# A change to a kernel

A Trainium2 kernel in raw Bass. Each change is traced through the code before it is run; then its result is given, and at the end why.

## The inputs

From the reference program:

~~~python
D_MODEL = 2048
BATCH = 1
SEQ = 512
DEPTH = 1
EXPAND = 2
D_MIX = EXPAND * D_MODEL
W_CONV = D_MIX // 2
W_ATTN = D_MIX - W_CONV
HEAD_DIM = 128
N_HEADS = W_ATTN // HEAD_DIM
CONV_WIDTH = 31
Q_BLOCK = 128
LN_EPS = 1e-5
DN_ALPHA = (2.0 * DEPTH) ** 0.25
DN_BETA = (8.0 * DEPTH) ** -0.25
SPLIT_SIZES = (
    W_CONV,
    W_CONV,
    W_CONV,
    W_ATTN,
    W_ATTN,
    W_ATTN,
    N_HEADS,
    W_ATTN,
)
D_IN = sum(SPLIT_SIZES)
kernel_name = "hybrid_conformer_conv_fox_attn_deepnorm"
_drawn_inputs = setup_inputs
def setup_inputs(seed: int = 0) -> dict:
    key = jax.random.key(seed)
    ks = jax.random.split(key, 12)
    x = jax.random.normal(ks[0], (BATCH, SEQ, D_MODEL), jnp.float32)
    w_in = jax.random.normal(ks[1], (D_MODEL, D_IN), jnp.float32) * D_MODEL ** -0.5
    b_small = 0.02 * jax.random.normal(ks[2], (D_IN,), jnp.float32)
    b_forget = 2.0 + 2.0 * jax.random.uniform(ks[3], (N_HEADS,), jnp.float32)
    f_off = sum(SPLIT_SIZES[:6])
    b_in = b_small.at[f_off:f_off + N_HEADS].set(b_forget)
    w_dw = jax.random.normal(ks[4], (CONV_WIDTH, W_CONV), jnp.float32) * CONV_WIDTH ** -0.5
    b_dw = 0.02 * jax.random.normal(ks[5], (W_CONV,), jnp.float32)
    g_conv_norm = 1.0 + 0.05 * jax.random.normal(ks[6], (W_CONV,), jnp.float32)
    b_conv_norm = 0.02 * jax.random.normal(ks[7], (W_CONV,), jnp.float32)
    w_out = jax.random.normal(ks[8], (D_MIX, D_MODEL), jnp.float32) * (D_MIX ** -0.5) * DN_BETA
    b_out = 0.02 * jax.random.normal(ks[9], (D_MODEL,), jnp.float32)
    g_post = 1.0 + 0.05 * jax.random.normal(ks[10], (D_MODEL,), jnp.float32)
    b_post = 0.02 * jax.random.normal(ks[11], (D_MODEL,), jnp.float32)
    return {"x": x, "w_in": w_in, "b_in": b_in, "w_dw": w_dw, "b_dw": b_dw,
            "g_conv_norm": g_conv_norm, "b_conv_norm": b_conv_norm,
            "w_out": w_out, "b_out": b_out, "g_post": g_post, "b_post": b_post}
def setup_inputs(seed=0):
    import zlib
    import numpy as np
    out = dict(_drawn_inputs(seed))
    spreads = {}
    factors = {'b_dw': 8.0, 'g_conv_norm': 7.41, 'b_conv_norm': 28.145, 'b_out': 3.336, 'b_post': 2.912}
    for name, (base, spread) in spreads.items():
        noise = np.random.default_rng([zlib.crc32(name.encode()), seed]).standard_normal(out[name].shape)
        drawn = base * np.exp(spread * noise) if base else spread * noise
        out[name] = __import__('jax').numpy.asarray(drawn.astype(out[name].dtype))
    for name, factor in factors.items():
        out[name] = (out[name] * factor).astype(out[name].dtype)
    return out
~~~

## The kernel

This version passes the check below. Parts that the changes do not touch are left out, as marked.

~~~python
import math
from contextlib import ExitStack
import concourse.bass as bass
from concourse import mybir
F32 = mybir.dt.float32
F32R = mybir.dt.float32r
ACT = mybir.ActivationFunctionType
ALU = mybir.AluOpType
P = 128
SEQ = 512
D = 2048
KT = D // P
HALF = KT // 2
NT = SEQ // P
HEADS = D // P
# ... lines 16 to 20 left out
TOK = SEQ // 2
VAL, GLU, GATE_C, Q, K, V, GATE_A = range(7)
F_COL = 6 * D
# ... lines 24 to 28 left out
UNITS = 7 * GROUPS
RING = 7
B11, B12, B22, SUM, B21 = range(5)
SOURCE = {1: B11, 2: B21, 3: B22, 4: SUM, 5: SUM, 6: SUM, 7: B12}
SLOTS = 3
R1, R1_ODD, R2, R5, U_BANK, BANK_A, BANK_B, BANK_C = range(8)
# ... lines 35 to 65 left out
def col_of(kind, i):
    return (F_COL + HEADS if kind == GATE_A else kind * D) + P * i
def parity(g):
    return 16 * (g // 2 + 1)
def build(nc, x, w_in, b_in, w_dw, b_dw, g_cn, b_cn, w_out, b_out, g_post, b_post, out, scratch):
    attn_dram = nc.dram_tensor("attn_rows_dram", (HEADS, P, SEQ), F32).ap()
    conv_dram = nc.dram_tensor("conv_rows_dram", (HEADS, P, SEQ), F32).ap()
    z_dram = nc.dram_tensor("gate_rows_dram", (HEADS, P, SEQ), F32).ap()
    ctx = ExitStack()
    with ctx:
        def sb(name, shape, dt=F32, where=ctx):
            return where.enter_context(nc.sbuf_tensor(name, shape, dt))
        def sem(name):
            return ctx.enter_context(nc.semaphore(name))
# ... lines 80 to 94 left out
        sb("xh_01", [P, 2, HALF, TOK], F32, over)
        x22 = sb("x22", [P, 2, 1024], F32, over)
        sb("xh_34", [P, 2, HALF, TOK], F32, over)
        x12 = sb("x12", [P, 2, 1024], F32, over)
        x21 = sb("x21", [P, 2, 1024], F32, over)
        sb("xl_01", [P, 2, HALF, TOK], F32, over)
        dw_rows = sb("dw_rows", [P, D], F32, over)
        over.close()
        xh = sb("xh", [P, 7, HALF, TOK], F32R)
        xl = sb("xl", [P, 7, HALF, TOK], F32R)
        whl = sb("whl", [P, SLOTS, 2, 1024], F32R)
# ... lines 106 to 117 left out
        x11 = sb("x11", [P, 2, 1024], F32, over)
        sb("parts_rest", [P, 2 * PT_LEN - 2048], F32, over)
        f_w = sb("f_w", [P, 4, HALF, F_WIDE], F32R, over)
        f_raw = sb("f_raw", [P, 2, HALF, HEADS], F32, over)
        f_sum = sb("f_sum", [P, HALF, HEADS], F32, over)
        sb("probs_rest", [P, 2 * SEQ + PR_AT[NT] - 4 * HALF * F_WIDE - 3 * HALF * HEADS], F32, over)
        xs1 = sb("xs1", [P, 2, 1024], F32, over)
# ... lines 125 to 130 left out
        cin = sb("cin", [P, 4, SEQ], F32, over)
        sq_sum = sb("sq_sum", [P, SEQ], F32, over)
        th_z = sb("th_z", [P, 2, SEQ], F32, over)
        mean = sb("mean", [P, SEQ], F32, over)
# ... lines 135 to 147 left out
        p1 = sb("p1", [P, TOK])
        p5 = sb("p5", [P, TOK])
        nu1 = sb("nu1", [P, TOK])
        c_tiles = sb("c_tiles", [P, 2, SEQ])
        csum = sb("csum", [P, SEQ])
        ident = sb("ident", [P, P])
# ... lines 154 to 172 left out
        ps = ctx.enter_context(nc.psum_tensor("ps", [P, 8, SEQ], F32))
        qh, ql, kh, kl = (parts[:, SEQ * n:SEQ * (n + 1)] for n in range(4))
        pth, ptl = parts[:, 0:PT_LEN], parts[:, PT_LEN:]
        rows = c_tiles[:, 1, 0:2 * P]
# ... lines 177 to 179 left out
        x_rows_of = {0: x11, 1: x12, 3: xs1, 4: x21, 6: x12, 5: x11, 2: x22}
# ... lines 181 to 200 left out
        def end_w(q, low):
            if q < 4:
                return (wl_last if low else wh_last)[:, q, :]
            if q < 7:
                return whl[:, (UNITS + E0 + q - 7) % SLOTS, low, :]
            return wx[:, low, :]
# ... lines 207 to 210 left out
        x_loaded = {q: [sem(f"x{q}_loaded{h}") for h in range(2)] for q in ("11", "12", "21", "22")}
        f_loaded, rows_loaded, fbias_loaded, dw_loaded = (sem("f_loaded"), sem("rows_loaded"), sem("fbias_loaded"),
                                                          sem("dw_loaded"))
        block_in = {block: [sem(f"{name}_in{p}") for p in range(2)]
                    for block, name in ((B11, "b11"), (B12, "b12"), (B22, "b22"), (B21, "b21"))}
        t3_in, t4_in = [sem(f"t3_in{p}") for p in range(2)], [sem(f"t4_in{p}") for p in range(2)]
# ... lines 217 to 223 stand in the diff
        c_loaded, z_loaded = [sem(f"c_loaded{n}") for n in range(4)], [sem(f"z_loaded{n}") for n in range(8)]
        bcast_loaded, res_loaded, stored = sem("bcast_loaded"), sem("res_loaded"), sem("stored")
        const_done, vec_const = sem("const_done"), sem("vec_const")
        xt_turned, ns1_done, s2_done, s3_done, s4_done = (sem("xt_turned"), sem("ns1_done"), sem("s2_done"),
                                                          sem("s3_done"), sem("s4_done"))
        xh_done, xl_done = sem("xh_done"), sem("xl_done")
        cols_turned, cols_done, taps_turned, taps_done = (sem("cols_turned"), sem("cols_done"), sem("taps_turned"),
# ... lines 231 to 233 left out
        high_done, low_done, unit_done = sem("high_done"), sem("low_done"), sem("unit_done")
        t1_done, t2_done = sem("t1_done"), sem("t2_done")
# ... lines 236 to 242 left out
        p_turned, pth_done, ptl_done, pv_done = sem("p_turned"), sem("pth_done"), sem("ptl_done"), sem("pv_done")
        gate_tanh, gate_done, attn_done = sem("gate_tanh"), sem("gate_done"), sem("attn_done")
        glu_tanh, u_done, tap_done, conv_done = sem("glu_tanh"), sem("u_done"), sem("tap_done"), sem("conv_done")
        csum_done, mean_done, mean_read = sem("csum_done"), sem("mean_done"), sem("mean_read")
        z1_tanh, z2_tanh, z1_done, z2_done = sem("z1_tanh"), sem("z2_tanh"), sem("z1_done"), sem("z2_done")
# ... lines 248 to 254 stand in the diff
        block = ctx.enter_context(nc.Block())
        @block.sync
        def _(sp):
            def load_block(g, block, half, tile):
                kind, i = kinds_of(g)[tile]
                c = col_of(kind, i)
                sp.dma_start(raw[:, ring(g, block), :].rearrange("p (k c) -> p k c", k=HALF),
                             w_in[1024 * half:1024 * (half + 1), c:c + P].rearrange("(k p) c -> p k c", p=P)) \
                  .then_inc(block_in[block][g % 2], 16)
            def loads(g):
                if g >= 2:
                    sp.wait_ge(low_done, at(g - 2, 4) + 1)
                load_block(g, B11, 0, 0)
                if g >= 2:
                    sp.wait_ge(t4_in[g % 2], parity(g - 2))
                load_block(g, B12, 0, 1)
                if g >= 1:
                    sp.wait_ge(low_done, at(g - 1, 1) + 1)
                    sp.wait_ge(t1_done, g)
                load_block(g, B22, 1, 1)
# ... lines 275 to 279 left out
                if g >= 1:
                    sp.wait_ge(low_done, at(g - 1, 3) + 1)
                    sp.wait_ge(t3_in[(g - 1) % 2], parity(g - 1))
                load_block(g, B21, 1, 0)
# ... lines 284 to 287 left out
            def load_bias(h):
                with nc.allow_non_contiguous_dma(reason="a row repeated over the partitions"):
# ... lines 290 to 292 left out
            def store_z2(g):
                j = 2 * (g - HEAD_GROUPS)
                sp.wait_ge(z2_done, g - HEAD_GROUPS + 1)
                sp.dma_start(z_dram[j + 1, :, :], tile_of(g, 1)).then_inc(z2_stored[g % 2], 16)
            def store_z1(g):
# ... lines 298 to 309 stand in the diff
                for h in range(2):
                    c = slice(SEQ * h, SEQ * (h + 1))
# ... lines 312 to 333 stand in the diff
            loads(1)
            for g in range(2, GROUPS):
                loads(g)
                if g >= 4 and g % 3 == 1 and g <= HEAD_GROUPS + 1:
                    i = (g - 4) // 3
# ... lines 339 to 341 left out
                    if i:
                        sp.wait_ge(conv_done, i)
                        sp.dma_start(conv_dram[i - 1, :, :], c_tiles[:, (i - 1) % 2, :]).then_inc(c_stored[(i - 1) % 2], 16)
# ... lines 345 to 349 left out
                if g == HEAD_GROUPS + 3:
                    sp.wait_ge(conv_done, HEADS)
                    sp.dma_start(conv_dram[HEADS - 1, :, :], c_tiles[:, 1, :]).then_inc(c_stored[1], 16)
                    sp.wait_ge(c_stored[0], 8 * HEADS)
                    sp.wait_ge(c_stored[1], 8 * HEADS)
# ... lines 355 to 366 stand in the diff
            load_out(1)
            sp.wait_ge(low_done, at(g, 1) + 1)
            sp.wait_ge(t1_done, g + 1)
            load_out(2)
            store_z2(g - 1)
# ... lines 372 to 378 left out
            sp.dma_start(ya_1[:, 4:8, :], attn_dram[12:16, :, :].rearrange("h p s -> p h s")).then_inc(ya_loaded[3], 16)
            def load_c(j):
                sp.dma_start(yc[:, 4 * j:4 * (j + 1), :], conv_dram[4 * j:4 * (j + 1), :, :].rearrange("h p s -> p h s")) \
                  .then_inc(c_loaded[j], 16)
            def load_z(j):
# ... lines 384 to 391 stand in the diff
            sp.wait_ge(low_done, UNITS + 1)
            load_out(3)
            load_c(1)
            store_z1(g)
            for par in range(2):
# ... lines 397 to 399 left out
            for t in range(4, OUT_STEPS):
                sp.wait_ge(low_done, UNITS + t - 2)
# ... lines 402 to 416 left out
        def _(pool):
            nc.gpsimd.memset(ident[:, :], 0.0).then_inc(const_done, 1)
            nc.gpsimd.memset(mask[:, :], 0.0).then_inc(const_done, 1)
            pool.wait_ge(const_done, 2)
            nc.gpsimd.affine_select(out=ident[:, :], in_=ident[:, :], compare_op=ALU.not_equal, fill=1.0,
# ... lines 422 to 430 left out
            def sum_4(g):
                pool.wait_ge(low_done, at(g, 6) + 1)
                pool.wait_ge(block_in[B21][g % 2], parity(g))
                nc.gpsimd.dma_start(raw[:, ring(g, SUM), :], raw[:, ring(g, B21), :], accum_op=ALU.add) \
# ... lines 435 to 445 left out
                nc.gpsimd.tensor_tensor(csum[:, :], csum[:, :], c_tiles[:, i % 2, :], ALU.add).then_inc(csum_done, 1)
            def add_square(j):
                pool.wait_ge(sq_done, j + 1)
                if j:
                    pool.wait_ge(sq_added, j)
# ... lines 451 to 464 stand in the diff
                sum_4(g)
                if g < HEAD_GROUPS and g % 3 == 0 and g >= 6:
                    add_conv(g // 3 - 2)
                if g == HEAD_GROUPS:
# ... lines 469 to 474 left out
            def repeat_row(dst, src):
                with nc.allow_non_contiguous_dma(reason="a row repeated over the partitions"):
                    nc.gpsimd.dma_start(dst[:, :], src.partition_broadcast(P)).then_inc(bcast_loaded, 16)
            pool.wait_ge(unit_done, UNITS + 4)
            repeat_row(bout_b, b_out)
            for t in range(NT):
# ... lines 481 to 483 left out
                nc.gpsimd.tensor_scalar(res[:, t, :], res[:, t, :], ALPHA, None, ALU.mult).then_inc(res_scaled, 1)
# ... lines 485 to 489 left out
            pool.wait_ge(yc_done, HEADS)
# ... lines 491 to 494 left out
        def _(act):
            def high(n):
                if n >= UNITS:
                    t = n - UNITS
                    act.wait_ge(out_in[t % 3], 16 * (t // 3 + 1))
                    act.wait_ge(unit_done, n - 2)
                    nc.scalar.activation(w_high(n), raw_out(t), ACT.Copy).then_inc(high_done, 1)
                    return
                g, m = UNIT_OF[n]
                if m == 1:
                    act.wait_ge(block_in[B11][g % 2], parity(g))
                elif m == 2:
                    act.wait_ge(block_in[B21][g % 2], parity(g))
                elif m == 3:
                    act.wait_ge(block_in[B22][g % 2], parity(g))
                elif m == 4:
                    act.wait_ge(t4_in[g % 2], parity(g))
                elif m == 5:
                    act.wait_ge(t1_done, g + 1)
                elif m == 6:
                    act.wait_ge(t2_done, g + 1)
                else:
                    act.wait_ge(t3_in[g % 2], parity(g))
                if n >= 3:
                    act.wait_ge(unit_done, n - 2)
                nc.scalar.activation(w_high(n), source(n), ACT.Copy).then_inc(high_done, 1)
            def x_high(f):
                at_f = 4 * X_ORDER.index(f)
                for b in range(4):
# ... lines 524 to 531 stand in the diff
            act.wait_ge(f_summed, 1)
            nc.scalar.activation(f_w[:, 2, :, 0:HEADS], f_sum[:, :, :], ACT.Copy).then_inc(fw_high, 1)
            act.wait_ge(fw_low, 2)
# ... lines 535 to 541 stand in the diff
            nc.scalar.activation(hcn[:, :], ps[:, R5, P:P + 3 * HEADS], ACT.Copy, scale=0.5).then_inc(cols_done, 1)
            act.wait_ge(cols_done, 3)
            def forget(step):
                if step == 0:
                    act.wait_ge(f_done, 1)
                    nc.scalar.activation(f_low[0:HEADS, :], ps[LOW_AT:LOW_AT + HEADS, U_BANK, :], ACT.Copy).then_inc(f_act, 1)
                    return
                act.wait_ge(f_vec, 1)
                nc.scalar.activation(fa, fz, ACT.Abs).then_inc(f_act, 1)
                act.wait_ge(f_act, 2)
                nc.scalar.activation(fa, fa, ACT.Exp, scale=-1.0).then_inc(f_act, 1)
                act.wait_ge(f_act, 3)
                nc.scalar.activation(fa, fa, ACT.Ln, bias=one[0:HEADS, :]).then_inc(f_act, 1)
            def evict(g, s):
                if s == 1 and g < GROUPS:
# ... lines 557 to 560 left out
                    nc.scalar.activation(p1[:, :], ps[:, g % 2, 0:TOK], ACT.Identity, bias=bias(cols, kind, i)) \
                      .then_inc(p1_done, 1)
                if s == 3 and g:
                    (kind, i), _ = kinds_of(g - 1)
                    act.wait_ge(unit_done, at(g - 1, 4) + 1)
                    nc.scalar.activation(tile_of(g - 1, 0)[:, TOK:SEQ], ps[:, (g - 1) % 2, 0:TOK], ACT.Identity,
                                         bias=bias(cols, kind, i)).then_inc(c21_done, 1)
                if s == 4:
# ... lines 569 to 572 left out
                    nc.scalar.activation(p5[:, :], ps[:, R5, 0:TOK], ACT.Identity, bias=bias(cols, kind, i), scale=-1.0) \
                      .then_inc(p5_done, 1)
                if s == 5:
# ... lines 576 to 579 left out
                    nc.scalar.activation(nu1[:, :], ps[:, g % 2, 0:TOK], ACT.Identity, bias=bias(cols, kind, i), scale=-1.0) \
                      .then_inc(nu1_done, 1)
            def attention(g, s):
# ... lines 583 to 614 left out
                if g % 3 == 0 and 0 < g <= HEAD_GROUPS:
# ... lines 616 to 626 left out
                    if s == 2:
                        act.wait_ge(p_turned, 3 * i + 3)
                        nc.scalar.activation(pth[:, 1024:PT_LEN], ps[:, BANK_C, 0:TOK], ACT.Copy).then_inc(pth_done, 1)
# ... lines 630 to 646 left out
            def square(j):
                act.wait_ge(cent_done, j + 1)
                if j >= 2:
                    act.wait_ge(sq_added, j - 1)
                nc.scalar.activation(c_tiles[:, j % 2, :], cin[:, j % 4, :], ACT.Square).then_inc(sq_done, 1)
            def root(step):
                if step == 0:
                    act.wait_ge(rstd_vec, 1)
                    nc.scalar.activation(root_tmp, var_row, ACT.Ln).then_inc(rstd_act, 1)
                else:
                    act.wait_ge(rstd_act, 1)
                    nc.scalar.activation(rstd[:, :], root_tmp, ACT.Exp, scale=-0.5).then_inc(rstd_act, 1)
            for g in range(GROUPS):
                for s in range(7):
# ... lines 661 to 671 stand in the diff
                    if g == 0 and s == 4:
                        x_high(5)
                    attention(g, s)
                    gates(g, s)
                    if g == 0 and s == 6:
# ... lines 677 to 679 left out
                        x_high(2)
                    if g == HEAD_GROUPS + 2 and s == 6:
                        act.wait_ge(mean_done, 1)
                        nc.scalar.activation(mean[:, :], ps[:, BANK_B, :], ACT.Copy).then_inc(mean_read, 1)
# ... lines 684 to 689 left out
            def split_y(t):
# ... lines 691 to 697 left out
                else:
                    act.wait_ge(yc_done, k - HEADS + 1)
                nc.scalar.activation(yh[:, t % 2, :], y_tile(k), ACT.Copy).then_inc(yh_done, 1)
            def finish_conv(j):
                act.wait_ge(norm_done, j + 1)
                if j >= 2:
                    act.wait_ge(yc_done, j - 1)
                g, b = bias(hcn, G_CN, j), bias(hcn, B_CN, j)
                nc.scalar.activation(th_c[:, j % 2, :], yc[:, j, :], ACT.Tanh, bias=b, scale=g).then_inc(aff_done, 1)
                g, b = bias(cn, G_CN, j), bias(cn, B_CN, j)
                nc.scalar.activation(aff_c[:, j % 2, :], yc[:, j, :], ACT.Identity, bias=b, scale=g).then_inc(aff_done, 1)
            split_y(0)
            high(UNITS + 1)
# ... lines 711 to 732 left out
            for t in range(E0):
                if t + 1 < E0:
                    split_y(t + 1)
                if t + 2 < E0:
                    high(UNITS + t + 2)
# ... lines 738 to 745 left out
        def _(pe):
# ... lines 747 to 750 left out
            def bank_of(g, m):
                return R2 if m == 2 else R5 if m in (3, 5) else g % 2
            def product(n, k):
# ... lines 754 to 756 left out
                return mm3(ps[:, bank_of(g, m), 0:TOK], w_high(n)[:, a], w_low(n)[:, a], xh[:, f, k, :], xl[:, f, k, :],
                           k == 0 and m in (1, 2, 5))
            def unit(n):
                g, m = UNIT_OF[n]
                if m == 1 and g >= 2:
                    pe.wait_ge(c21_done, g - 1)
                elif m == 2 and g:
                    pe.wait_ge(c11_done, g)
                    if g == 1:
                        pe.wait_ge(taps_done, 1)
                elif m == 4:
                    pe.wait_ge(c22_done, g + 1)
                elif m == 5:
                    if g:
                        pe.wait_ge(c12_done, g)
                    else:
                        pe.wait_ge(cols_done, 3)
                elif m == 6:
                    pe.wait_ge(p1_done, g + 1)
                elif m == 3:
                    pe.wait_ge(p5_done, g + 1)
                elif m == 7:
                    pe.wait_ge(nu1_done, g + 1)
                pe.wait_ge(low_done, n + 1)
                if g == 1 and m == 1:
                    pe.wait_ge(xl_done, X_BANKS)
                for k in range(HALF):
# ... lines 784 to 790 stand in the diff
            def turn_x(f, b):
                j = 4 * X_ORDER.index(f) + b
                if f in quarter and b % 2 == 0:
                    pe.wait_ge(x_loaded[quarter[f]][b // 2], 16)
                if f in made and b == 0:
                    pe.wait_ge(made[f], 1)
                if j >= 4:
                    pe.wait_ge(xl_done, j - 3)
                for kk in range(2):
                    for tile in range(2):
                        o, k = TOK * kk + P * tile, 2 * b + kk
                        last = nc.tensor.transpose(ps[:, x_bank(j), o:o + P], x_rows_of[f][:, tile, P * k:P * (k + 1)],
                                                   ident[:, :])
                last.then_inc(xt_turned, 1)
            def f_terms(terms, first=False):
                for w, f, r in terms:
                    c = slice(TOK * r, TOK * (r + 1))
                    pe.wait_ge(xl_done, 4 * X_ORDER.index(f) + 4)
                    for k in range(HALF):
                        nc.tensor.matmul(ps[0:F_WIDE, U_BANK, c], f_w[:, w, k, :], xh[:, f, k, :],
                                         start=first and (w, k) == (0, 0), stop=False, skip_group_check=True)
                        last = nc.tensor.matmul(ps[0:HEADS, U_BANK, c], f_w[:, w, k, 0:HEADS], xl[:, f, k, :],
                                                start=False, stop=True, skip_group_check=True)
# ... lines 814 to 828 stand in the diff
                if i:
                    pe.wait_ge(attn_done, i)
                else:
                    pe.wait_ge(taps_done, 1)
                for b, o in ((3, ps[:, BANK_A, :]), (2, ps[:, BANK_B, 0:384]), (0, ps[:, BANK_B, 384:512]),
                             (1, ps[:, BANK_C, 0:TOK])):
# ... lines 835 to 838 left out
            def turn_v(i):
# ... lines 840 to 842 left out
                for b in range(NT):
                    last = nc.tensor.transpose(ps[:, BANK_C, P * b:P * (b + 1)], v[:, P * b:P * (b + 1)], ident[:, :])
                last.then_inc(v_turned, 1)
            def turn_p(i, j, bank, at_col):
                for b in range(j, NT):
                    o = at_col + P * (b - j)
                    last = nc.tensor.transpose(ps[:, bank, o:o + P], probs[:, PR_AT[b] + P * j:PR_AT[b] + P * (j + 1)],
                                               ident[:, :])
# ... lines 851 to 865 left out
            for g in range(GROUPS + 1):
                for s in range(7):
                    n = slot_unit(g, s)
                    if n:
                        unit(n)
# ... lines 871 to 877 stand in the diff
                        pe.wait_ge(dw_loaded, 16)
                        pe.wait_ge(c11_done, 1)
                        for c in range(HEADS):
                            last = nc.tensor.transpose(ps[:, R2, TAPS * c:TAPS * (c + 1)],
                                                       dw_rows[0:TAPS, P * c:P * (c + 1)], ident[0:TAPS, 0:TAPS])
# ... lines 883 to 906 left out
            def ready(t):
                pe.wait_ge(low_done, UNITS + t + 1)
                pe.wait_ge(yl_done, t + 1)
            def step_mm(t, tokens=range(NT), first=False):
                for n in tokens:
                    for g in range(2):
                        if first and t == 0:
# ... lines 914 to 923 left out
                            elif bank(n, g) == R5:
# ... lines 925 to 952 left out
        def _(dve):
            vec = nc.vector
            def low(n):
                dve.wait_ge(high_done, n + 1)
                src = source(n) if n < UNITS else raw_out(n - UNITS)
                vec.tensor_tensor(w_low(n), src, w_high(n), ALU.subtract).then_inc(low_done, 1)
            def sum_1(g):
                dve.wait_ge(block_in[B11][g % 2], parity(g))
                dve.wait_ge(block_in[B12][g % 2], parity(g))
                if g >= 1:
                    dve.wait_ge(low_done, at(g - 1, 7) + 1)
                vec.tensor_tensor(raw[:, ring(g, SUM), :], raw[:, ring(g, B11), :], raw[:, ring(g, B12), :],
                                  ALU.add).then_inc(t1_done, 1)
            def sum_2(g):
                dve.wait_ge(low_done, at(g, 5) + 1)
# ... lines 968 to 974 left out
            def x_low(f):
                at_f = 4 * X_ORDER.index(f)
                if f == 2:
                    dve.wait_ge(taps_turned, 1)
                for b in range(4):
                    dve.wait_ge(xh_done, at_f + b + 1)
                    hi = xh[:, f, 2 * b:2 * b + 2, :].rearrange("p k t -> p (k t)")
                    lo = xl[:, f, 2 * b:2 * b + 2, :].rearrange("p k t -> p (k t)")
                    if f == 6:
                        vec.scalar_tensor_tensor(out=lo, in0=ps[:, x_bank(at_f + b), :], scalar=-1.0, in1=hi,
                                                 op0=ALU.mult, op1=ALU.subtract).then_inc(xl_done, 1)
# ... lines 986 to 992 stand in the diff
            dve.wait_ge(f_summed, 1)
            vec.tensor_tensor(f_w[:, 0:2, :, LOW_AT:F_WIDE].rearrange("p a k c -> p (a k) c"),
                              f_raw[:, :, :, :].rearrange("p a k c -> p (a k) c"),
                              f_w[:, 0:2, :, 0:HEADS].rearrange("p a k c -> p (a k) c"), ALU.subtract).then_inc(fw_low, 1)
# ... lines 997 to 1015 stand in the diff
                                             op0=ALU.add, op1=ALU.add).then_inc(f_vec, 1)
                    return
                dve.wait_ge(f_act, 4)
                vec.scalar_tensor_tensor(out=fm, in0=fz, scalar=0.0, in1=fa, op0=ALU.min, op1=ALU.subtract) \
                   .then_inc(f_vec, 1)
                dve.wait_ge(vec_const, 4)
                dve.wait_ge(f_vec, 2)
                vec.tensor_tensor_scan(fcum, one_row, fm, 0.0, ALU.mult, ALU.add).then_inc(f_vec, 1)
                dve.wait_ge(f_vec, 3)
                vec.tensor_scalar(neg_cum[0:HEADS, :], fcum, -1.0 / SCALE, None, ALU.mult).then_inc(f_vec, 1)
                vec.memset(csum[:, :], 0.0).then_inc(vec_const, 1)
            def conv(i, count):
                o = c_tiles[:, i % 2, :]
                for n in range(conv_at[0], min(conv_at[0] + count, TAPS)):
                    w = TAPS - 1 - n
                    tap = taps[:, i, w:w + 1]
                    if n == 0:
# ... lines 1033 to 1036 left out
                        vec.tensor_scalar(o, ps[:, U_BANK, :], tap, bias(cn, B_DW, i), ALU.mult, ALU.add).then_inc(tap_done, 1)
                    else:
                        dve.wait_ge(tap_done, i * (TAPS - 1) + n)
                        vec.scalar_tensor_tensor(out=o[:, n:], in0=ps[:, U_BANK, 0:SEQ - n], scalar=tap, in1=o[:, n:],
                                                 op0=ALU.mult, op1=ALU.add) \
# ... lines 1042 to 1053 left out
            def evict(g, s):
                if s == 3 and g < GROUPS:
# ... lines 1056 to 1059 left out
                    vec.tensor_tensor(tile_of(g, 0)[:, 0:TOK], ps[:, R2, 0:TOK], p1[:, :], ALU.add).then_inc(c11_done, 1)
                if s == 6 and g < GROUPS:
# ... lines 1062 to 1071 left out
                    vec.tensor_tensor(tile_of(g, 1)[:, 0:TOK], nu1[:, :], ps[:, R5, 0:TOK], ALU.subtract).then_inc(c12_done, 1)
                if s == 0 and g:
                    dve.wait_ge(p5_done, g)
                    dve.wait_ge(unit_done, at(g - 1, 7) + 1)
                    vec.tensor_tensor(tile_of(g - 1, 1)[:, TOK:SEQ], p5[:, :], ps[:, (g - 1) % 2, 0:TOK], ALU.subtract) \
                       .then_inc(c22_done, 1)
            def attention(g, s):
                if g % 3 == 1 and g < HEAD_GROUPS:
                    i = g // 3
                    if s == 2:
                        dve.wait_ge(kh_done, i + 1)
                        vec.tensor_tensor(kl, tile_of(g - 1, 1), kh, ALU.subtract).then_inc(kl_done, 1)
                    if s == 5:
                        dve.wait_ge(qh_done, i + 1)
                        vec.tensor_tensor(ql, tile_of(g - 1, 0), qh, ALU.subtract).then_inc(ql_done, 1)
                if g % 3 == 2 and g < HEAD_GROUPS:
                    i = g // 3
                    if s == 0:
                        dve.wait_ge(mask_done, NT * (i + 1))
                        for n, (b, src) in enumerate(((3, ps[:, BANK_A, :]), (2, ps[:, BANK_B, 0:384]),
                                                      (0, ps[:, BANK_B, 384:512]), (1, ps[:, BANK_C, 0:TOK]))):
# ... lines 1093 to 1095 left out
                            vec.tensor_tensor_reduce(o, src, o, 1.0, 4.0 * MASKED, ALU.add, ALU.max,
                                                     row_max[:, b:b + 1]).then_inc(max_done, 1)
                        dve.wait_ge(max_done, 8 * (i + 1))
                        vec.tensor_scalar(neg_max[:, :], row_max[:, :], -SCALE, None, ALU.mult).then_inc(negmax_done, 1)
# ... lines 1100 to 1102 left out
                    if s == 4:
                        dve.wait_ge(gate_tanh, i + 1)
                        o = tile_of(g - 1, 1)
                        vec.scalar_tensor_tensor(out=o, in0=tile_of(g, 1), scalar=1.0, in1=o, op0=ALU.add, op1=ALU.mult) \
                           .then_inc(gate_done, 1)
                if g % 3 == 0 and 0 < g <= HEAD_GROUPS:
                    i = g // 3 - 1
                    if s == 0:
                        dve.wait_ge(vh_done, i + 1)
                        vec.tensor_tensor(vl[:, :], ps[:, BANK_C, :], vh[:, :], ALU.subtract).then_inc(vl_done, 1)
                    if s in (1, 2):
                        c = slice(512 * (s - 1), 512 * s)
                        dve.wait_ge(pth_done, 3 * i + s)
                        vec.tensor_tensor(ptl[:, c], ps[:, (BANK_A, BANK_B)[s - 1], :], pth[:, c], ALU.subtract) \
                           .then_inc(ptl_done, 1)
                    if s == 3:
                        dve.wait_ge(pth_done, 3 * i + 3)
                        vec.tensor_tensor(ptl[:, 1024:], ps[:, BANK_C, 0:TOK], pth[:, 1024:], ALU.subtract) \
                           .then_inc(ptl_done, 1)
                    if s == 4:
# ... lines 1123 to 1127 left out
                        vec.scalar_tensor_tensor(out=ps[:, U_BANK, :], in0=tile_of(g - 1, 1), scalar=1.0, in1=tile_of(g - 1, 0),
                                                 op0=ALU.add, op1=ALU.mult).then_inc(u_done, 1)
                        conv_at[0] = 0
            def gated_head(g, s):
                if g % 3 == 0 and 0 < g <= HEAD_GROUPS and s == 5:
# ... lines 1133 to 1135 left out
                    vec.scalar_tensor_tensor(out=tile_of(g - 1, 1), in0=ps[:, BANK_A, :], scalar=0.5,
                                             in1=tile_of(g - 2, 1), op0=ALU.mult, op1=ALU.mult).then_inc(attn_done, 1)
            def gates(g, s):
# ... lines 1139 to 1141 left out
                if s == 2:
                    dve.wait_ge(z2_tanh, m)
                    o = tile_of(g - 1, 1)
                    vec.scalar_tensor_tensor(out=o, in0=th_z[:, 1, :], scalar=1.0, in1=o, op0=ALU.add, op1=ALU.mult) \
                       .then_inc(z2_done, 1)
                if s == 5:
                    dve.wait_ge(z1_tanh, m)
                    o = tile_of(g - 1, 0)
                    vec.scalar_tensor_tensor(out=o, in0=th_z[:, 0, :], scalar=1.0, in1=o, op0=ALU.add, op1=ALU.mult) \
                       .then_inc(z1_done, 1)
            def center(j):
                dve.wait_ge(mean_read, 1)
                dve.wait_ge(cin_loaded[j % 4], 16 * (j // 4 + 1))
                o = cin[:, j % 4, :]
                vec.tensor_tensor(o, o, mean[:, :], ALU.subtract).then_inc(cent_done, 1)
# ... lines 1157 to 1159 left out
            def root_end():
                dve.wait_ge(rstd_act, 2)
                vec.tensor_tensor(root_tmp, rstd[:, :], rstd[:, :], ALU.mult).then_inc(rstd_vec, 1)
                dve.wait_ge(rstd_vec, 2)
                vec.tensor_tensor(root_tmp, root_tmp, var_row, ALU.mult).then_inc(rstd_vec, 1)
                dve.wait_ge(rstd_vec, 3)
                vec.tensor_scalar(root_tmp, root_tmp, -0.5, 1.5, ALU.mult, ALU.add).then_inc(rstd_vec, 1)
                dve.wait_ge(rstd_vec, 4)
                vec.tensor_tensor(rstd[:, :], rstd[:, :], root_tmp, ALU.mult).then_inc(rstd_vec, 1)
            dve.wait_ge(cols_done, 3)
            for g in range(GROUPS):
                for s in range(7):
                    n = slot_unit(g, s)
                    i, count = convs(g, s)
# ... lines 1174 to 1183 stand in the diff
                            x_low(4)
                        if n == 1:
# ... lines 1186 to 1192 stand in the diff
                        x_low(5)
                    if g == 0 and s == 6:
                        x_low(2)
                    attention(g, s)
                    conv(i, count - before)
# ... lines 1198 to 1204 left out
                        root_end()
            def split_y(t):
                dve.wait_ge(yh_done, t + 1)
                vec.tensor_tensor(yl[:, t % 2, :], y_tile(t % PER_PASS), yh[:, t % 2, :], ALU.subtract).then_inc(yl_done, 1)
            def normed(j):
# ... lines 1210 to 1215 stand in the diff
                s = aff_c[:, j % 2, :]
                vec.scalar_tensor_tensor(out=s, in0=th_c[:, j % 2, :], scalar=1.0, in1=s, op0=ALU.add, op1=ALU.mult) \
                   .then_inc(act_done, 1)
                dve.wait_ge(act_done, j + 1)
                dve.wait_ge(z_loaded[j % 8], 16 * (j // 8 + 1))
                vec.scalar_tensor_tensor(out=yc[:, j, :], in0=s, scalar=0.25, in1=z_slot(j), op0=ALU.mult, op1=ALU.mult) \
                   .then_inc(yc_done, 1)
            split_y(0)
            evict(GROUPS, 0)
            low(UNITS + 1)
# ... lines 1226 to 1238 left out
            for t in range(E0):
# ... lines 1240 to 1249 left out
                if t + 2 < E0:
                    low(UNITS + t + 2)
# ... lines 1252 to 1257 left out
            for q in range(END):
                dve.wait_ge(high_done, UNITS + E0 + q + 1)
                vec.tensor_tensor(end_w(q, 1), raw_out(E0 + q), end_w(q, 0), ALU.subtract).then_inc(low_done, 1)
                dve.wait_ge(yh_done, E0 + q + 1)
                vec.tensor_tensor(end_y(yl, yl_last, yl_end, q), y_tile(PER_PASS - END + q),
                                  end_y(yh, yh_last, yh_end, q), ALU.subtract).then_inc(yl_done, 1)
            dve.wait_ge(bcast_loaded, 48)
            dve.wait_ge(stats_done, NT)
            for n in range(NT):
# ... lines 1267 to 1275 left out
                for h in range(2):
                    r, c = res[:, n, 1024 * h:1024 * (h + 1)], slice(1024 * h, 1024 * (h + 1))
                    vec.scalar_tensor_tensor(out=r, in0=r, scalar=mv[:, 0:1], in1=gpost_b[:, c],
                                             op0=ALU.subtract, op1=ALU.mult).then_inc(scaled_done, 1)
# ... lines 1280 to 1282 left out
                vec.scalar_tensor_tensor(out=newton[:, :], in0=rs[:, :], scalar=var_eps[:, :], in1=rs[:, :],
                                         op0=ALU.mult, op1=ALU.mult).then_inc(fin_vec, 1)
                dve.wait_ge(fin_vec, base + 6)
                vec.tensor_scalar(newton[:, :], newton[:, :], -0.5, 1.5, ALU.mult, ALU.add).then_inc(fin_vec, 1)
                dve.wait_ge(fin_vec, base + 7)
                vec.tensor_tensor(rs[:, :], rs[:, :], newton[:, :], ALU.mult).then_inc(fin_vec, 1)
                dve.wait_ge(fin_vec, base + 8)
                dve.wait_ge(scaled_done, 2 * n + 2)
                for h in range(2):
                    r, c = res[:, n, 1024 * h:1024 * (h + 1)], slice(1024 * h, 1024 * (h + 1))
                    vec.scalar_tensor_tensor(out=r, in0=r, scalar=rs[:, :], in1=bpost_b[:, c],
                                             op0=ALU.mult, op1=ALU.add).then_inc(row_done, 1)
_INS = ["x", "w_in", "b_in", "w_dw", "b_dw", "g_conv_norm", "b_conv_norm", "w_out", "b_out", "g_post", "b_post"]
# ... lines 1296 to 1310 left out
~~~

## The check

Each version is built for the chip and then run in the instruction-level simulator with its race detector on. The run must end, and the outputs must be finite and agree with the reference within bounds. A version can fail by a data race, a semaphore race, a deadlock, NaN or inf, wrong values, a read of memory that it has not written, or a refusal by the build. The simulator fills memory that was never written with NaN and refuses most reads of bytes that still belong to an earlier tile.

## Change 1, to the kernel above

~~~diff
--- before.py
+++ after.py
@@ -217,7 +217,6 @@
         out_in = [sem(f"out_in{n}") for n in range(3)]
         cum_stored, bias_loaded = sem("cum_stored"), sem("bias_loaded")
         y_stored, c_stored = sem("y_stored"), [sem(f"c_stored{p}") for p in range(2)]
-        cent_stored = [sem(f"cent_stored{p}") for p in range(4)]
         z1_stored, z2_stored = [sem(f"z1_stored{p}") for p in range(2)], [sem(f"z2_stored{p}") for p in range(2)]
         cin_loaded = [sem(f"cin_loaded{n}") for n in range(4)]
         ya_loaded = [sem(f"ya_loaded{n}") for n in range(4)]
@@ -248,7 +247,8 @@
         cent_done, sq_done, sq_added = sem("cent_done"), sem("sq_done"), sem("sq_added")
         var_done, rstd_act, rstd_vec = sem("var_done"), sem("rstd_act"), sem("rstd_vec")
         yh_done, yl_done = sem("yh_done"), sem("yl_done")
-        norm_done, aff_done, act_done, yc_done = sem("norm_done"), sem("aff_done"), sem("act_done"), sem("yc_done")
+        cent2_done, norm_done, aff_done, act_done, yc_done = (sem("cent2_done"), sem("norm_done"), sem("aff_done"),
+                                                              sem("act_done"), sem("yc_done"))
         res_scaled, res_ready, sum_done, evac_done = sem("res_scaled"), sem("res_ready"), sem("sum_done"), sem("evac_done")
         end_done, fin_vec, fin_act, row_done = sem("end_done"), sem("fin_vec"), sem("fin_act"), sem("row_done")
         stats_done, scaled_done = sem("stats_done"), sem("scaled_done")
@@ -298,12 +298,8 @@
                 j = 2 * (g - HEAD_GROUPS)
                 sp.wait_ge(z1_done, g - HEAD_GROUPS + 1)
                 sp.dma_start(z_dram[j, :, :], tile_of(g, 0)).then_inc(z1_stored[g % 2], 16)
-            def store_cent(j):
-                sp.wait_ge(cent_done, j + 1)
-                sp.dma_start(conv_dram[j, :, :], cin[:, j % 4, :]).then_inc(cent_stored[j % 4], 16)
             def load_cin(j):
                 if j >= 4:
-                    sp.wait_ge(cent_stored[j % 4], 16 * (j // 4))
                     sp.wait_ge(sq_done, j - 3)
                 sp.dma_start(cin[:, j % 4, :], conv_dram[j, :, :]).then_inc(cin_loaded[j % 4], 16)
             def load_x(q, dst, tokens, half):
@@ -312,22 +308,18 @@
                     src = x[0, tokens:tokens + TOK, 1024 * half + SEQ * h:1024 * half + SEQ * (h + 1)]
                     sp.dma_start(dst[:, :, c], src.rearrange("(t p) d -> p t d", p=P)).then_inc(x_loaded[q][h], 16)
             load_x("11", x11, 0, 0)
+            load_x("12", x12, 0, 1)
             load_block(0, B11, 0, 0)
-            with nc.allow_non_contiguous_dma(reason="16 columns of w_in"):
-                for h in range(2):
-                    src = w_in[1024 * h:1024 * (h + 1), F_COL:F_COL + HEADS]
-                    sp.dma_start(f_raw[:, h, :, :], src.rearrange("(k p) c -> p k c", p=P)).then_inc(f_loaded, 16)
-            load_x("12", x12, 0, 1)
+            load_x("21", x21, TOK, 0)
+            load_block(0, B21, 1, 0)
+            load_x("22", x22, TOK, 1)
             sp.dma_start(rows[0:6 * HEADS, 0:P], b_in[0:6 * D].rearrange("(j p) -> j p", p=P)).then_inc(rows_loaded, 16)
             sp.dma_start(rows[6 * HEADS:7 * HEADS, 0:P],
                          b_in[F_COL + HEADS:F_COL + HEADS + D].rearrange("(j p) -> j p", p=P)).then_inc(rows_loaded, 16)
             for n, vec in enumerate((b_dw, g_cn, b_cn)):
                 sp.dma_start(rows[n * HEADS:(n + 1) * HEADS, P:2 * P],
                              vec.rearrange("(j p) -> j p", p=P)).then_inc(rows_loaded, 16)
-            load_block(0, B21, 1, 0)
-            load_x("21", x21, TOK, 0)
             load_block(0, B12, 0, 1)
-            load_x("22", x22, TOK, 1)
             load_block(0, B22, 1, 1)
             sp.dma_start(fbias[:, :], b_in[F_COL:F_COL + HEADS].rearrange("(j p) -> j p", p=1)).then_inc(fbias_loaded, 16)
             sp.dma_start(dw_rows[0:TAPS, :], w_dw).then_inc(dw_loaded, 16)
@@ -355,12 +347,8 @@
                     sp.wait_ge(pv_done, HEADS)
                 if HEAD_GROUPS + 3 <= g < HEAD_GROUPS + 7:
                     for j in range(4 * (g - HEAD_GROUPS - 3), 4 * (g - HEAD_GROUPS - 2)):
-                        if j >= 4:
-                            store_cent(j - 4)
                         load_cin(j)
             g = GROUPS - 1
-            for j in range(HEADS - 4, HEADS):
-                store_cent(j)
             sp.wait_ge(low_done, at(g - 1, 4) + 1)
             load_out(0)
             sp.wait_ge(t4_in[(g - 1) % 2], parity(g - 1))
@@ -384,8 +372,6 @@
                 if j >= 8:
                     sp.wait_ge(yc_done, j - 7)
                 sp.dma_start(z_slot(j), z_dram[j, :, :]).then_inc(z_loaded[j % 8], 16)
-            for j in range(4):
-                sp.wait_ge(cent_stored[j], 64)
             sp.wait_ge(unit_done, at(g, 7) + 1)
             load_c(0)
             store_z2(g)
@@ -451,14 +437,11 @@
                     nc.gpsimd.tensor_tensor(sq_sum[:, :], sq_sum[:, :], c_tiles[:, j % 2, :], ALU.add).then_inc(sq_added, 1)
                 else:
                     nc.gpsimd.tensor_copy(sq_sum[:, :], c_tiles[:, 0, :]).then_inc(sq_added, 1)
-            pool.wait_ge(x_loaded["21"][0], 16)
-            pool.wait_ge(x_loaded["21"][1], 16)
-            pool.wait_ge(xt_turned, 4)
-            nc.gpsimd.tensor_tensor(x11[:, :, :], x11[:, :, :], x21[:, :, :], ALU.subtract).then_inc(s3_done, 1)
             for g in range(GROUPS):
                 sum_3(g)
                 if g == 0:
                     pool.wait_ge(s2_done, 1)
+                    pool.wait_ge(low_done, 3)
                     nc.gpsimd.tensor_tensor(x12[:, :, :], x12[:, :, :], x21[:, :, :], ALU.add).then_inc(s4_done, 1)
                 if g < HEAD_GROUPS and g % 3 == 1:
                     masks(g // 3)
@@ -524,8 +507,11 @@
                     act.wait_ge(xt_turned, X_BANKS if f == 2 else at_f + b + 1)
                     nc.scalar.activation(xh[:, f, 2 * b:2 * b + 2, :].rearrange("p k t -> p (k t)"), ps[:, x_bank(at_f + b), :],
                                          ACT.Copy, scale=-1.0 if f == 6 else 1.0).then_inc(xh_done, 1)
+            with nc.allow_non_contiguous_dma(reason="16 columns of w_in"):
+                for h in range(2):
+                    src = w_in[1024 * h:1024 * (h + 1), F_COL:F_COL + HEADS]
+                    nc.scalar.dma_start(f_raw[:, h, :, :], src.rearrange("(k p) c -> p k c", p=P)).then_inc(f_loaded, 16)
             x_high(0)
-            high(0)
             act.wait_ge(f_loaded, 32)
             nc.scalar.activation(f_w[:, 0:2, :, 0:HEADS].rearrange("p a k c -> p (a k) c"),
                                  f_raw[:, :, :, :].rearrange("p a k c -> p (a k) c"), ACT.Copy).then_inc(fw_high, 1)
@@ -535,7 +521,10 @@
             act.wait_ge(vec_const, 3)
             nc.scalar.activation(f_w[:, 3, :, :], f_w[:, 2, :, :], ACT.Copy, scale=-1.0).then_inc(fw_done, 1)
             x_high(1)
+            high(0)
             high(1)
+            x_high(3)
+            high(2)
             act.wait_ge(cols_turned, 1)
             nc.scalar.activation(cols[:, :], ps[:, R5, 0:7 * HEADS], ACT.Copy).then_inc(cols_done, 1)
             nc.scalar.activation(cn[:, :], ps[:, R5, P:P + 3 * HEADS], ACT.Copy).then_inc(cols_done, 1)
@@ -661,11 +650,8 @@
                     n = slot_unit(g, s)
                     if n is not None:
                         high(n + 2)
-                    if g == 0 and s == 0:
-                        x_high(3)
-                        x_high(4)
-                    if g == 1 and s in (0, 2):
-                        forget(s)
+                    if (g, s) in ((0, 6), (1, 1)):
+                        forget(g)
                     evict(g, s)
                     if g == 0 and s == 1:
                         x_high(6)
@@ -784,7 +770,7 @@
                     if g == 0 and m != 4 and k % 2 == 0:
                         pe.wait_ge(xl_done, 4 * X_ORDER.index(FACTOR[m]) + k // 2 + 1)
                     last = product(n, k)
-                    if g == 0 and m in (1, 5, 6, 3, 7) and k % 2:
+                    if (g, m) == (0, 5) and k % 2:
                         turn_x(X_ORDER[X_ORDER.index(FACTOR[m]) + 1], k // 2)
                 last.then_inc(unit_done, 1)
             pe.wait_ge(const_done, 3)
@@ -814,15 +800,12 @@
                 return last
             quarter = {0: "11", 1: "12", 2: "22"}
             made = {3: ns1_done, 4: s2_done, 6: s4_done, 5: s3_done}
-            for b in range(4):
-                turn_x(0, b)
-            unit(0)
-            pe.wait_ge(rows_loaded, 16 * 5)
-            nc.tensor.transpose(ps[:, R5, 0:7 * HEADS], rows[0:7 * HEADS, 0:P], ident[0:7 * HEADS, 0:7 * HEADS])
-            nc.tensor.transpose(ps[:, R5, P:P + 3 * HEADS], rows[0:3 * HEADS, P:2 * P],
-                                ident[0:3 * HEADS, 0:3 * HEADS]).then_inc(cols_turned, 1)
+            for f in (0, 1):
+                for b in range(4):
+                    turn_x(f, b)
             pe.wait_ge(fw_done, 1)
             f_terms(((0, 0, 0), (2, 0, 1)), True)
+            unit(0)
             def scores(i):
                 pe.wait_ge(ql_done, i + 1)
                 pe.wait_ge(kl_done, i + 1)
@@ -871,7 +854,14 @@
                     if g == 0 and s == 1:
                         for b in range(4):
                             turn_x(3, b)
+                        pe.wait_ge(rows_loaded, 16 * 5)
+                        nc.tensor.transpose(ps[:, R5, 0:7 * HEADS], rows[0:7 * HEADS, 0:P], ident[0:7 * HEADS, 0:7 * HEADS])
+                        nc.tensor.transpose(ps[:, R5, P:P + 3 * HEADS], rows[0:3 * HEADS, P:2 * P],
+                                            ident[0:3 * HEADS, 0:3 * HEADS]).then_inc(cols_turned, 1)
                         f_terms(((1, 1, 0),))
+                    if g == 0 and s in (3, 4, 5):
+                        for b in range(4):
+                            turn_x((6, 5, 2)[s - 3], b)
                     if g == 0 and s == 3:
                         f_terms(((1, 3, 1),))
                     if g == 0 and s == 5:
@@ -986,7 +976,6 @@
                     else:
                         vec.tensor_tensor(lo, ps[:, x_bank(at_f + b), :], hi, ALU.subtract).then_inc(xl_done, 1)
             x_low(0)
-            low(0)
             dve.wait_ge(f_loaded, 32)
             vec.tensor_tensor(f_sum[:, :, :], f_raw[:, 0, :, :], f_raw[:, 1, :, :], ALU.add).then_inc(f_summed, 1)
             dve.wait_ge(fw_high, 2)
@@ -997,19 +986,24 @@
             vec.tensor_tensor(f_w[:, 2, :, LOW_AT:F_WIDE], f_sum[:, :, :], f_w[:, 2, :, 0:HEADS], ALU.subtract) \
                .then_inc(fw_low, 1)
             x_low(1)
+            low(0)
+            for h in range(2):
+                dve.wait_ge(x_loaded["21"][h], 16)
+            dve.wait_ge(xt_turned, 4)
+            vec.tensor_tensor(x11[:, :, :], x11[:, :, :], x21[:, :, :], ALU.subtract).then_inc(s3_done, 1)
             low(1)
+            for h in range(2):
+                dve.wait_ge(x_loaded["22"][h], 16)
+            vec.tensor_tensor(xs1[:, :, :], x22[:, :, :], x21[:, :, :], ALU.subtract).then_inc(ns1_done, 1)
             sum_1(0)
-            def x_sums():
-                for h in range(2):
-                    dve.wait_ge(x_loaded["21"][h], 16)
-                    dve.wait_ge(x_loaded["22"][h], 16)
-                vec.tensor_tensor(xs1[:, :, :], x22[:, :, :], x21[:, :, :], ALU.subtract).then_inc(ns1_done, 1)
-                dve.wait_ge(ns1_done, 1)
-                dve.wait_ge(s3_done, 1)
-                vec.scalar_tensor_tensor(out=x21[:, :, :], in0=x11[:, :, :], scalar=-1.0, in1=x22[:, :, :],
-                                         op0=ALU.mult, op1=ALU.subtract).then_inc(s2_done, 1)
+            dve.wait_ge(ns1_done, 1)
+            dve.wait_ge(s3_done, 1)
+            vec.scalar_tensor_tensor(out=x21[:, :, :], in0=x11[:, :, :], scalar=-1.0, in1=x22[:, :, :],
+                                     op0=ALU.mult, op1=ALU.subtract).then_inc(s2_done, 1)
+            low(2)
+            x_low(3)
             def forget(step):
-                if step == 1:
+                if step == 0:
                     dve.wait_ge(f_act, 1)
                     dve.wait_ge(fbias_loaded, 16)
                     vec.scalar_tensor_tensor(out=fz, in0=ps[0:HEADS, U_BANK, :], scalar=fbias[:, :], in1=f_low[0:HEADS, :],
@@ -1174,10 +1168,8 @@
                     before = 0 if g % 3 == 0 and s == 4 else count // 2
                     conv(i, before)
                     if n is not None:
-                        low(n + 2)
-                        if n == 0:
-                            x_sums()
-                            x_low(3)
+                        if n:
+                            low(n + 2)
                         if n + 2 < UNITS and UNIT_OF[n + 2][1] == 5:
                             sum_2(UNIT_OF[n + 2][0])
                         if n == 0:
@@ -1186,7 +1178,7 @@
                             x_low(6)
                     if s == 5 and g < GROUPS - 1:
                         sum_1(g + 1)
-                    if g == 1 and s in (1, 3):
+                    if g == 1 and s in (0, 2):
                         forget(s)
                     evict(g, s)
                     if g == 0 and s == 4:
@@ -1210,6 +1202,8 @@
                 dve.wait_ge(c_loaded[j // 4], 16)
                 dve.wait_ge(rstd_vec, 5)
                 o = yc[:, j, :]
+                vec.tensor_tensor(o, o, mean[:, :], ALU.subtract).then_inc(cent2_done, 1)
+                dve.wait_ge(cent2_done, j + 1)
                 vec.tensor_tensor(o, o, rstd[:, :], ALU.mult).then_inc(norm_done, 1)
             def gated(j):
                 dve.wait_ge(aff_done, 2 * j + 2)
~~~

### Trace

1. The hunks, in order.
- `cent_stored` is removed and `cent2_done` is added.
- `store_cent` is removed, with the `cent_stored` wait in `load_cin` and the four waits for 64 before `load_c(0)`. `conv_dram` now keeps uncentred rows.
- SP load order: x11, x12, B11, x21, B21, x22, rows, B12, B22. The `f_raw` loads move to the ACT queue.
- The `s3_done` subtract moves from Pool to DVE. Pool gains `low_done >= 3` before the `s4_done` add.
- ACT prologue: `high(0)` moves after `x_high(1)`; `x_high(3)` and `high(2)` are added. In the loop, `x_high(3)` and `x_high(4)` are removed and `forget` moves to (0,6) and (1,1). The lines `if n is not None: high(n + 2)` are unchanged.
- PE: the interleaved `turn_x` stays only for (0,5). `turn_x(0..1)` and `f_terms` precede `unit(0)`. The `cols` transposes into R5 move into slot (0,1). `turn_x(6,5,2)` moves to slots 3, 4, 5.
- DVE prologue: `low(0)`, s3, `low(1)`, ns1, `sum_1(0)`, s2, `low(2)`, `x_low(3)`. The loop has `if n: low(n + 2)`. `forget` moves to s = 0, 2.
- `normed` subtracts `mean` from `yc` before the `rstd` multiply.

2. The value n = 0 in the loops. The passing DVE loop holds `if n == 0: x_sums()` inside `if n is not None`, so `slot_unit` returns 0 for one slot of g = 0. PE's `if n: unit(n)` skips that slot because `unit(0)` runs in the prologue. The changed DVE loop skips it too, with `if n: low(n + 2)`, since `low(2)` is now in its prologue. The ACT loop still reads `if n is not None: high(n + 2)`. Hence ACT runs `high(0)`, `high(1)`, `high(2)` in the prologue and `high(2)` again at n = 0. The body of `slot_unit` is left out; the removed `if g == 0 and s == 0: x_high(3)` stood beside DVE's `if n == 0: ... x_low(3)`, which places n = 0 at slot (0,0).

3. The second `high(2)`. Its waits are the block wait of its m, already met by the first call, and `if n >= 3: act.wait_ge(unit_done, n - 2)`, skipped for n = 2. It writes `w_high(2)` again and increments `high_done` to 4. DVE's prologue `low(2)` waits `high_done >= 3` and reads `w_high(2)`: `vec.tensor_tensor(w_low(n), src, w_high(n), ALU.subtract)`. Does anything order the rewrite after that read? Between the two calls ACT waits only on `cols_turned >= 1` and `cols_done >= 3`. PE raises `cols_turned` in slot (0,1) after `unit(1)`, `turn_x(3, b)` and `rows_loaded`. `unit(1)` waits `low_done >= 2`, which is `low(1)`, not `low(2)`. `turn_x(3, ·)` waits `ns1_done >= 1` and `xl_done >= j - 3`, at most 8 for j = 8..11, all raised before `low(2)`. No chain runs from `low(2)` to the rewrite, so the two accesses to `w_high(2)` are unordered if both execute.

4. The shift in `high_done`. From the duplicate on, `high(n)` is increment n + 2, while `low(n)` waits `n + 1`. `low(3)` waits 4, which the second `high(2)` supplies, so it may read `w_high(3)` before or during `high(3)`. Every later `low(n)` is short by one in the same way. Whether this point is reached depends on the next step.

5. The removed `x_high(4)`. The passing ACT stream has `x_high` for 0, 1, 3, 4, 6, 5, 2. The changed one has 0, 1, 3 in the prologue, 6 at (0,1), 5 at (0,4), 2 at (0,6). The printed hunk covers the loop from `slot_unit` to `x_high(6)`, and `x_high(4)` is not in it. Lines 677 to 679 are left out and unchanged, and the passing code already had its `x_high(4)` in the removed lines. `xh_done` therefore reaches 24, not 28, and nothing writes `xh[:, 4]`. The order 0, 1, 3, 4, 6, 5, 2 is the one DVE follows; `X_ORDER` itself is left out.

6. Slot n = 0 on DVE. It waits `cols_done >= 3`, then runs `sum_2` where unit 2 has m = 5, then `x_low(4)`. With index 3, `at_f` = 12 and the first wait is `xh_done >= 13`. After the prologue `xh_done` is 12. The next increments come from `x_high(6)` at ACT slot (0,1), whose first wait is `xt_turned >= 17`. PE's turns of f = 4 (j = 12..15) come inside unit (0,5) and bring `xt_turned` to 16. Turn 17 is `turn_x(6, 0)` at PE slot 3, with j = 16 and `pe.wait_ge(xl_done, j - 3)`, that is `xl_done >= 13`. That increment is the first of `x_low(4)`. DVE waits on ACT, ACT on PE, PE on DVE: the cycle holds on every schedule. PE also needs `low(3)` for `unit(3)`, and DVE issues that only after `x_low(4)`.

7. An earlier cycle in the prologue? `x_high(3)` on ACT waits `xt_turned >= 9`, raised in PE slot (0,1) after `unit(1)`. That needs `low(1)`, which needs `high(1)`, issued before `x_high(3)`, and `ns1_done`, raised before `sum_1(0)`. DVE's `low(2)` waits `high(2)`, which follows `x_high(3)`. `x_high(3)` needs turns j = 8..11, which need `xl_done >= 8`, already given. If unit 2 has m = 5, `high(2)` needs `t1_done >= 1`, and `sum_1(0)` precedes `low(2)`. PE then issues the `cols` transposes before `f_terms(((1, 1, 0),))`. The prologue completes, so ACT passes `cols_done >= 3` and executes the second `high(2)`, which precedes `forget`, `evict` and `x_high(6)` in its stream. The unordered write of step 3 thus happens before the stall of step 6.

8. The first `high(2)` against older contents. Slot 2 of `whl` is fresh for n = 2. The two ACT writes to `w_high(2)` are separated by `act.wait_ge(cols_done, 3)`. PE's `unit(2)` reads `w_high(2)` after `low_done >= 3` and, for m = 5, `cols_done >= 3`. Neither wait covers the rewrite, which ACT issues after the same `cols_done` value. That makes a second unordered pair: ACT writing while PE reads the weights.

9. Remaining places. The moved s3 subtract waits both `x_loaded["21"]` halves and `xt_turned >= 4`, and its SBUF operands are legal on DVE. The s2 write to `x21` waits `ns1_done` and `s3_done`. The plain fp32 `f_raw` DMA is legal from ACT. `load_cin(j)` keeps `sq_done >= j - 3`, and `square` follows `cent_done`, so the `cin` slot is free. In `normed`, `cent2_done >= j + 1` orders subtract before multiply. `mean` is allocated in an `over` region, and whether `yc` or another late tile overlaps it is in lines left out. That part of the kernel lies beyond the stall.

10. Weighing. Two faults follow from printed lines. The stall of step 6 is certain on every schedule. The rewrite of `w_high(2)` executes before it and is unordered against both `low(2)` and `unit(2)`, which also execute before the stall. The extra `high_done` increment has no wait that it meets until `low(3)`, which lies behind the blocked `x_low(4)`, so the semaphore fault of step 4 is not reached. The forecast is a data race on `w_high(2)` in `whl`, reported before the deadlock, with the deadlock second.

Verdict before the run: it fails with a data race (chance of passing: 2 in 100).

### Result

The version failed with a data race.

~~~text
RaceCondition: Single-core race (core 0)
WRITE(whl) without proper synchronization with prior op READ(whl) which is DVE instruction #22, but this WRITE is only synchronized with DVE instructions through #20.
Prior Instruction I-17429 : DVE TensorTensor wait:S[high_done]>=3 out=[dt.float32r@whl_set+5120:[[6144, 128], [1, 1024]]] in=[dt.float32@raw_set+3072:[[7168, 128], [1, 1024]], dt.float32r@whl_set+4096:[[6144, 128], [1, 1024]]] op=AluOpType.subtract  update:S[low_done]++1
Current Instruction I-1635 : ACT Activation wait:S[t1_done]>=1 out=[dt.float32r@whl_set+4096:[[6144, 128], [1, 1024]]] in=[dt.float32@raw_set+3072:[[7168, 128], [1, 1024]], 0, 1, 0] func=ActivationFunctionType.Copy  update:S[high_done]++1
~~~

## Trying a fix

Step 3 found it: ACT's I-1635, the second `high(2)`, rewrites `whl` after waiting only `t1_done` >= 1, unordered after DVE #22, `low(2)`. ACT must skip `high(2)` at n = 0. Steps 5 and 6's missing `x_high(4)` must return in slot (0,0), before `x_high(6)`.

~~~diff
--- before.py
+++ after.py
@@ -649,6 +649,8 @@
                 for s in range(7):
                     n = slot_unit(g, s)
-                    if n is not None:
+                    if n:
                         high(n + 2)
+                    if g == 0 and s == 0:
+                        x_high(4)
                     if (g, s) in ((0, 6), (1, 1)):
                         forget(g)
~~~

Each high part is now written once, so `high_done` again matches `low(n)`. `x_high(4)` waits for turns 13 to 16 in `unit(2)`, whose inputs the prologues supply; `x_low(4)` then releases `turn_x(6, 0)`, so the cycle is gone. What stays open is hidden late code: `mean` may share bytes with `yc`, and `load_c(0)` has lost the `cent_stored` waits. The left-out layout decides that, so passing is likely but not sure. Chance of passing: 68 in 100.

The patched version passed the check.

The run confirms the repair in the simulator; the patched version was not run on a chip. It cures the fault, adds no wait beyond the `xt_turned` waits inside the restored `x_high(4)`, and gives up no other part of the change. The two edits, the guard and the restored call, were not tested apart. "waiting only `t1_done` >= 1" holds for I-1635's own wait: `act.wait_ge(cols_done, 3)` also stands before it. "must return in slot (0,0)" is too strong: any place before `x_high(6)` that closes no other cycle serves. The forecast's turn numbers rest on left-out tables.

## Why change 1 failed

The rule comes from the message: a write must be ordered by semaphores after an earlier read of the same bytes on another engine. In the kernel before the change, the loop line issued the only `high(2)`, and `low(2)` waited on it.

The Trainium skill, "Trainium Architecture — The Big Picture", states that engines run in parallel and order only through semaphores. While `low(2)` runs, the rewrite copies an unchanged source, so this pair alone may be benign. After `low(2)`, `sum_2(0)` likely overwrites the `SUM` block that the rewrite reads (its write is in lines left out), so the rewrite may put other values into the weights that `unit(2)` reads. The failing version would likely hang on a chip through the missing `x_high(4)` (not run).

The trace in hindsight. Steps 2 and 3 decided it, and they hold. The `t1_done` wait in I-1635 settles the open condition of steps 7 and 8: unit 2 has m = 5. Steps 2, 5 and 6 rested on the left-out `slot_unit` and `X_ORDER`. The further faults named, the cycle through the missing `x_high(4)`, the `high_done` shift and the overlap with `unit(2)`, were never reported by a run; the patched version has none of them. Its pass settles the `mean` doubt of step 9 for the simulator only.

To carry over. When a loop's first trip is moved into a prologue, check the loop guard on every engine that shares the counter, so that the trip is issued exactly once. Count each engine's calls before and after to catch a call that was duplicated or dropped.
